# A change to a kernel

A Trainium2 kernel in raw Bass. Each change is traced through the code before it is run; then its result is given, and at the end why.

## The inputs

From the reference program:

~~~python
D_MODEL = 1024
BATCH = 1
SEQ = 512
DEPTH = 1
DEC_BATCH = 8
DEC_SEQ = 4
PAST_LEN = 4096
PAGE_SIZE = 128
RWKV_HEADS = 8
RWKV_HEAD_DIM = 64
RWKV_WIDTH = RWKV_HEADS * RWKV_HEAD_DIM
LORA_W = 64
LORA_A = 64
LORA_V = 32
LORA_G = 128
RWKV_SPLITS = (RWKV_WIDTH, 2 * RWKV_WIDTH, 3 * RWKV_WIDTH, 3 * RWKV_WIDTH + LORA_W, 3 * RWKV_WIDTH + LORA_W + LORA_A)
RWKV_COLS = 3 * RWKV_WIDTH + LORA_W + LORA_A + LORA_G
GN_EPS = RWKV_HEAD_DIM * 1e-5
CONV_WIDTH = 31
CONV_CH = 512
CONV_BUF = CONV_WIDTH - 1
N_MEM = 256
MEM_HEADS = 4
MEM_HEAD_DIM = 128
MEM_WIDTH = MEM_HEADS * MEM_HEAD_DIM
N_BRANCH = 3
OFF_GLU = RWKV_COLS
OFF_Q = OFF_GLU + 2 * CONV_CH
OFF_GATE = OFF_Q + MEM_WIDTH
IN_COLS = OFF_GATE + N_BRANCH * D_MODEL
N_EXPERTS = 128
TOP_K = 8
D_EXPERT = 256
D_SHARED = 256
ROUTED_SCALE = 2.5
MOE_BLOCK = 64
LN_EPS = 1e-5
ALPHA = (2 * DEPTH) ** 0.25
BETA = (8 * DEPTH) ** -0.25
kernel_name = 'rwkv7_conformer_memattn_moe_deepnorm_step'
~~~

The reference program's inputs, by name, type and shape:

~~~text
x_prompt: float32 [1, 512, 1024]
x_sample: float32 [8, 4, 1024]
state_wkv: float32 [1, 8, 8, 64, 64]
state_shift: float32 [1, 8, 1024]
state_conv: float32 [1, 8, 30, 512]
cache_mem_k: float32 [1, 8, 256, 4, 128]
cache_mem_v: float32 [1, 8, 256, 4, 128]
mem_prompt: float32 [1, 256, 1024]
w_in: float32 [1, 1024, 6400]
w_in_vmix: float32 [0, 1024, 32]
mu_shift: float32 [1, 1792]
mu_vmix: float32 [0, 32]
w0: float32 [1, 512]
w_up: float32 [1, 64, 512]
a0: float32 [1, 512]
a_up: float32 [1, 64, 512]
v0: float32 [0, 512]
v_up: float32 [0, 32, 512]
g_up: float32 [1, 128, 512]
k_k: float32 [1, 512]
k_a: float32 [1, 512]
r_k: float32 [1, 8, 64]
lnx_g: float32 [1, 512]
lnx_b: float32 [1, 512]
w_o_a: float32 [1, 512, 1024]
conv_w: float32 [1, 31, 512]
conv_b: float32 [1, 512]
cn_g: float32 [1, 512]
cn_b: float32 [1, 512]
w_o_b: float32 [1, 512, 1024]
w_mem_kv: float32 [1, 1024, 1024]
w_o_c: float32 [1, 512, 1024]
w_out: float32 [1, 1024, 1024]
ln1_g: float32 [1, 1024]
ln1_b: float32 [1, 1024]
ln2_g: float32 [1, 1024]
ln2_b: float32 [1, 1024]
w_router: float32 [1, 1024, 128]
b_router: float32 [1, 128]
w_e1: float32 [1, 128, 1024, 256]
w_e3: float32 [1, 128, 1024, 256]
w_e2: float32 [1, 128, 256, 1024]
w_s1: float32 [1, 1024, 256]
w_s3: float32 [1, 1024, 256]
w_s2: float32 [1, 256, 1024]
~~~

## The kernel

This version passes the check below. Parts that the changes do not touch are left out, as marked.

~~~python
from contextlib import ExitStack
import concourse.bass as bass
from concourse import mybir
F32 = mybir.dt.float32
U32 = mybir.dt.uint32
I32 = mybir.dt.int32
ALU = mybir.AluOpType
ACT = mybir.ActivationFunctionType
AX = mybir.AxisListType
ds = bass.ds
P = 128
D = 1024
KD = D // P
SEQ, BS, TS = 512, 8, 4
SB = TS + 1
NS = BS * SB
NT = SEQ + NS
# ... lines 18 to 40 left out
TILES = [(i * P, P) for i in range(SEQ // P)] + [(SEQ, NS)]
NTT = len(TILES)
# ... lines 43 to 70 left out
        self.arena = self.sb("arena", [P, ARENA])
# ... lines 72 to 89 left out
    def sem(self, name):
        if name not in self.sems:
            self.sems[name] = self.nc.alloc_semaphore(name=name)
        return self.sems[name]
# ... lines 94 to 116 left out
def stage_load(nc, m, io):
# ... lines 118 to 130 left out
    for i, (c0, n) in enumerate(TILES):
        for g in range(2):
            groups.append((s_x[i], 16 if i < NTT - 1 else 16 * (1 + TS), n,
                           [xtok[0:n, i, (4 * g + k) * P:(4 * g + k + 1) * P] for k in range(4)],
                           xT[:, 4 * g:4 * g + 4, c0:c0 + n]))
# ... lines 136 to 327 left out
    up, down, before = m.at(O_UP, KW, SEQ), m.at(O_DOWN, KW, SEQ), cum
# ... lines 329 to 337 left out
    sem = m.sem
# ... lines 339 to 965 left out
    up, down, before = m.at(O_UP, KW, SEQ), m.at(O_DOWN, KW, SEQ), m.at(O_BEFORE, KW, NT)
# ... lines 967 to 983 left out
    sem = m.sem
# ... lines 985 to 1234 left out
    sem = m.sem
# ... lines 1236 to 1238 left out
    I = KD // 2
# ... lines 1240 to 1489 left out
O_HT = O_MERGED + KD * NT
O_INFO = O_HT + KD * NT
O_LN = O_INFO + NTT * NEP * 3
assert O_PLACE + NTT * NEP <= O_MERGED and O_LN + 2 * D <= O_TOP
O_SACT = O_MERGED
O_SSAM = O_SACT + 2 * NT
O_SSIL = O_SSAM + 2 * BS * TS
THIRD = NT // 3
O_REST = O_PLACE + NTT * NEP
O_PICK = O_REST + NTT * NE
assert O_PICK + 3 * NE <= O_MERGED
O_SMALLS = O_LN + 2 * D
assert O_SMALLS + 8 * NTT + 32 <= O_TOP
O_OH = O_TOP + 2 * WEXP
O_GATES = O_OH + 2 * NTT * P
assert O_GATES + 4 <= ARENA
O_XG = 2 * WEXP
O_XTE = O_XG + 2 * D
assert O_XTE + 2 * KD * P <= O_WS[0]
O_YG = O_SSIL + 2 * THIRD
O_HE = O_YG + 2 * D
O_SE = O_HE + DE
O_HTE = O_SE + DE
assert O_HTE + DE <= O_HT
O_RES = O_XTE + 2 * KD * P
O_W2S = O_RES + NTT * D
assert O_W2S + 2 * D <= O_PLACE
ABSENT = 4096.0
MAX_ROUNDS = (BS * TS + SEQ + SLOTS - 1) // SLOTS
NP = NE // 2
EARLY_GROUPS = ((0, 0, 3), (0, 1, 7))
def mix_programs(m, io):
    merged, hT = m.at(O_MERGED, KD, NT), m.at(O_HT, KD, NT)
    wout, xr, z = m.at(O_WOUT, KD, D), m.at(O_XROWS, 2, D), m.at(O_LNZ, 2, D)
    lnp, junk, wr = m.at(O_LN, 2, D), m.at(O_JUNK, D), m.at(O_WR, KD, NE)
    ws = [m.at(o, KD, DE) for o in O_WS]
    sact, ssil = m.at(O_SACT, 2, NT), m.at(O_SSIL, 2, THIRD)
    ssam = m.at(O_SSAM, 2, BS * TS)
    stats, score = m.at(O_MSTAT, NTT, 8), m.at(O_SCORE, NTT, NE)
    place, info, bias = m.at(O_PLACE, NTT, NEP), m.at(O_INFO, NTT, NEP, 3), m.at(O_BR, NE)
    picked, counts, rest = m.at(O_OH, NTT, NE), m.at(O_OH + NTT * NE, NTT, NE), m.at(O_REST, NTT, NE)
    sel, rank, gated = (m.at(O_PICK + x * NE, NE) for x in range(3))
    top8, small = m.at(O_SMALLS, NTT, 8), m.at(O_SMALLS + 8 * NTT, 32)
    xg, yg = m.at(O_XG, 2, D), m.at(O_YG, 2, D)
    xt, onehot = m.at(O_XTE, 2, KD, P), m.at(O_OH, 2, NTT, 2, SLOTS)
    hid, sil, hidT, gates = m.at(O_HE, DE), m.at(O_SE, DE), m.at(O_HTE, 2, P), m.at(O_GATES, 4)
    weights = [m.at(o, 3, 2 * D) for o in O_WEXP]
    w13 = [w[:, 0:2, :].rearrange("p x (c n) -> p x c n", c=KD) for w in weights]
    w2 = [w[:, 2, :].rearrange("p (c n) -> p c n", c=2) for w in weights]
    sem = m.sem
    s_pick, s_pos = sem("experts_picked"), sem("queue_places")
    s_z, s_mean, s_sq = sem("z_product"), sem("z_mean"), sem("z_squares")
    s_var, s_dev, s_h = sem("z_variance"), sem("z_deviation"), sem("h_rows_ready")
    s_ht0, s_hc0, s_rt, s_rc = sem("h_turned"), sem("h_turned_copied"), sem("router_done"), sem("router_copied")
    s_sh, s_ss, s_sa = sem("shared_hidden"), sem("shared_silu"), sem("shared_act")
    s_oh, s_slot, s_idx = sem("one_hot_ready"), sem("slots_found"), sem("slot_indices_ready")
    s_in = [sem(f"rows_gathered_{v}") for v in range(2)]
    s_out = [sem(f"rows_scattered_{v}") for v in range(2)]
    s_t, s_xt = sem("pair_rows_turned"), sem("pair_rows_copied")
    s_gu, s_sil, s_hid = sem("pair_products"), sem("pair_silu"), sem("pair_hidden")
    s_ht, s_hc, s_y = sem("hidden_turned"), sem("hidden_copied"), sem("pair_output")
    s_yv, s_ya = sem("output_scaled_vector"), sem("output_scaled_scalar")
    s_w13 = [sem(f"expert_w13_{v}") for v in range(2)]
    s_w2 = [sem(f"expert_w2_{v}") for v in range(2)]
    s_rounds = sem("rounds_known")
    S = SLOTS
    p_slot, p_turn, p_gu, p_ht, p_y = m.ps[0], m.ps[1:3], m.ps[3], m.ps[4], m.ps[5:7]
    def z_bank(i, h):
        n = TILES[i][1]
        at = HD * h if n <= HD else 0
        return m.ps[2 * (i % 2) + h][at:at + n, :]
    def rounds(eng):
        eng.wait_ge(s_rounds, 1)
        return eng.value_load(m.rounds[0:1, 0:1], min_val=1, max_val=MAX_ROUNDS)
    def sync(sp):
        sp.wait_ge(sem("x_again_1"), 16)
        for e in (2, 3):
            prefetch_expert(sp, m, io, e)
        for i, (c0, n) in enumerate(TILES):
            if i == NTT - 1:
                sp.wait_ge(s_z, NTT)
# ... lines 1571 to 1577 stand in the diff
        def load(r, done, v, e):
            sp.wait_ge(s_gu, NP * r + done + 1)
            for t in range(2):
                load_w13(sp, m, io, e + t, 2 * v + t, s_w13[v])
            sp.wait_ge(s_y, NP * r + done + 1)
            for t in range(2):
                load_w2(sp, m, io, e + t, 2 * v + t, s_w2[v])
        with sp.Fori(0, count) as r:
            with sp.Fori(0, NP // 2 - 1) as i:
                for v in range(2):
                    load(r, 2 * i + v, v, 4 * i + 4 + 2 * v)
            with sp.If(r < count - 1):
                for v in range(2):
                    load(r, NP - 2 + v, v, 2 * v)
        res, w2s = m.at(O_RES, NTT, D), m.at(O_W2S, 2, D)
        for i, (c0, n) in enumerate(TILES[:-1]):
            sp.dma_start(res[:, i, :], io["h_rows"][c0:c0 + n, :]).then_inc(sem("h_rows_back"), 16)
        for t in range(TS):
            sp.dma_start(res[t:BS * TS:TS, NTT - 1, :], io["h_rows"][SEQ + 1 + t:NT:SB, :]).then_inc(sem("h_rows_back"), 16)
        sp.dma_start(w2s, io["w_s2"][0].rearrange("(k p) n -> p k n", p=P)).then_inc(sem("shared_down_loaded"), 16)
    def gpsimd(pool):
        pool.memset(score[:, NTT - 1, :], 1.0).then_inc(sem("score_zeroed"), 1)
        for x, name in enumerate(("ln1_g", "ln1_b")):
            pool.dma_start(lnp[:, x, :], io[name][0:1, :].to_broadcast([P, D]))\
                .then_inc(sem("ln1_loaded"), 16)
        pool.wait_ge(sem("tile_merged"), KD)
        for i, (c0, n) in enumerate(TILES):
            if i >= 2:
                pool.wait_ge(s_mean, i - 1)
            if i < NTT - 1:
                pool.dma_start(xr[:, i % 2, :], io["x_prompt"][0, c0:c0 + n, :]).then_inc(sem(f"x_again_{i}"), 16)
            else:
                pool.dma_start(xr[0:NS:SB, i % 2, :], io["state_shift"][0]).then_inc(sem(f"x_again_{i}"), 16)
                for t in range(TS):
                    pool.dma_start(xr[1 + t:NS:SB, i % 2, :], io["x_sample"][:, t, :]).then_inc(sem(f"x_again_{i}"), 16)
        pool.wait_ge(s_mean, NTT)
        pool.wait_ge(sem("h_rows_out_0"), 32)
        for v in range(2):
            pool.dma_start(xg[:, v, :], io["x_prompt"][0, 0:P, :]).then_inc(s_out[v], 16)
        for v in range(2):
            pool.wait_ge(s_out[v], 16)
        pool.wait_ge(sem("h_rows_out_0"), 48)
        pool.wait_ge(sem("h_rows_out_1"), 32)
        def gather(g, v, w):
            pool.wait_ge(s_idx, g + 2)
            pool.wait_ge(s_t, g + 1)
            pool.sem_inc(sem("gathers_begun"), 1)
            pool.indirect_dma_start(xg[:, v, :], None, io["h_rows"][:, :],
                                    bass.IndirectOffsetOnAxis(ap=m.index[:, w, 0:1], axis=0),
                                    bounds_check=NT - 1, oob_is_err=False).then_inc(s_in[v], 16)
        pool.sem_inc(s_t, 2)
        for n in range(AHEAD):
            gather(n, n, n)
        count = rounds(pool)
        with pool.Fori(0, count) as r:
            with pool.Fori(0, NP // 4) as i:
                for u in range(4):
                    n = 4 * i + u
                    gather(NP * r + n + AHEAD, u % 2, (u + AHEAD) % 4)
                    pool.wait_ge(s_yv, NP * r + n + 2)
                    pool.wait_ge(s_ya, NP * r + n + 2)
                    pool.sem_inc(sem("scatters_begun"), 1)
                    pool.indirect_dma_start(io["routed_rows"][:, :],
                                            bass.IndirectOffsetOnAxis(ap=m.index[:, u, 1:2], axis=0),
                                            yg[:, u % 2, :], None,
                                            bounds_check=NT * TOPK - 1, oob_is_err=False).then_inc(s_out[u % 2], 16)
    def tensor(pe):
        def product(i, ks):
            c0, n = TILES[i]
            if i >= 2 and ks[0] == 0:
                pe.wait_ge(s_mean, i - 1)
            for k in ks:
                if i == 0:
                    pe.wait_ge(sem("tile_merged"), k + 1)
                for h in range(2):
                    mm = pe.matmul(z_bank(i, h), merged[:, k, c0:c0 + n], wout[:, k, h * 512:(h + 1) * 512],
                                   start=(k == 0), stop=(k == KD - 1))
            if ks[-1] == KD - 1:
                mm.then_inc(s_z, 1)
        def turn_h(i):
            c0, n = TILES[i]
            pe.wait_ge(s_h, i + 1)
            if i >= 1:
                pe.wait_ge(s_hc0, i)
            for k in range(KD):
                mm = pe.transpose(m.ps[4 + k // 4][:, (k % 4) * n:(k % 4 + 1) * n], z[0:n, i % 2, k * P:(k + 1) * P],
                                  m.ident[0:n, 0:n])
            mm.then_inc(s_ht0, 1)
        def route(i):
            c0, n = TILES[i]
            pe.wait_ge(s_hc0, i + 1)
            if i >= 2:
                pe.wait_ge(s_rc, i - 1)
            for k in range(KD):
                mm = pe.matmul(m.ps[6 + i % 2][0:n, 0:NE], hT[:, k, c0:c0 + n], wr[:, k, :], start=(k == 0), stop=(k == KD - 1))
            mm.then_inc(s_rt, 1)
        def shared_half(x, j, first, bank):
            for k in range(KD):
                mm = pe.matmul(m.ps[bank][:, x * THIRD:(x + 1) * THIRD], ws[x][:, k, j * P:(j + 1) * P],
                               m.arena[:, ds(first + O_HT + k * NT, THIRD)], start=(k == 0), stop=(k == KD - 1))
            return mm
        def shared(x, g):
            j, third, bank = EARLY_GROUPS[g]
            mm = shared_half(x, j, third * THIRD, bank)
            if x == 1:
                mm.then_inc(s_sh, 1)
        def shared_late(j, first, done):
            pe.wait_ge(s_sa, done)
            shared_half(0, j, first, 7)
            shared_half(1, j, first, 7).then_inc(s_sh, 1)
        def find_slots(g, n, v):
            pe.wait_ge(s_oh, g + 1)
            pe.wait_ge(s_idx, g + 1)
            for i in range(NTT):
                mm = pe.matmul(p_slot[:, 0:6], onehot[:, v, i].rearrange("p e s -> p (e s)"),
                               info[:, i, ds(2 * n, 2), :].rearrange("p e x -> p (e x)"), start=(i == 0), stop=(i == NTT - 1))
            mm.then_inc(s_slot, 1)
        def turn(v):
            for c in range(KD):
                mm = pe.transpose(p_turn[c // 4][:, (c % 4) * P:(c % 4 + 1) * P], xg[:, v, c::KD], m.ident[:, :])
            mm.then_inc(s_t, 1)
        first, second = range(KD // 2), range(KD // 2, KD)
        pe.wait_ge(sem("w_out_loaded"), 32)
        product(0, range(KD))
        product(1, range(KD))
        turn_h(0)
        pe.wait_ge(sem("router_loaded"), 16)
        for i in range(2, NTT):
            product(i, first)
            route(i - 2)
            product(i, second)
            turn_h(i - 1)
        route(NTT - 2)
        pe.wait_ge(sem("shared_loaded"), 32)
        pe.wait_ge(s_mean, NTT - 1)
        shared(0, 0)
        turn_h(NTT - 1)
        route(NTT - 1)
        shared(1, 0)
        pe.wait_ge(s_hc0, NTT)
        pe.wait_ge(s_pick, 4)
        pe.matmul(m.ps[4][:, :], m.upper[:, 0, :], picked[:, 0:4, :].rearrange("p a n -> p (a n)"), start=True, stop=False)
        pe.matmul(m.ps[4][:, :], m.ones[:, :], counts[:, 0:4, :].rearrange("p a n -> p (a n)"), start=False, stop=True)\
          .then_inc(s_pos, 1)
        pe.wait_ge(s_pick, NTT)
        pe.matmul(m.ps[5][:, 0:NE], m.upper[:, 0, :], picked[:, 4, :], start=True, stop=False)
        pe.matmul(m.ps[5][:, 0:NE], m.ones[:, :], counts[:, 4, :], start=False, stop=True)
        pe.matmul(m.ps[5][:, NE:2 * NE], m.ones[:, :], counts[:, 4, :], start=True, stop=False)
# ... lines 1726 to 1735 stand in the diff
        pe.wait_ge(s_sa, 1)
        with pe.Fori(0, count) as r:
            with pe.Fori(0, NP // 2) as i:
                for v in range(2):
                    n = 2 * i + v
                    pe.wait_ge(s_w13[v], (64 * NP // 2) * r + 64 * i + 64)
                    pe.wait_ge(s_xt, NP * r + n + 1)
                    for c in range(KD):
                        for t in range(2):
                            mm = pe.matmul(p_gu[t * S:(t + 1) * S, :], xt[:, v, c, t * S:(t + 1) * S],
                                           w13[2 * v + t][:, :, c, :], start=(c == 0), stop=(c == KD - 1))
                    mm.then_inc(s_gu, 1)
                    pe.wait_ge(s_in[1 - v], (16 * NP // 2) * r + 16 * i + 16 * v + 16)
                    turn(1 - v)
                    pe.wait_ge(s_hid, NP * r + n + 1)
                    for j in range(2):
                        mm = pe.transpose(p_ht[:, j * P:(j + 1) * P], hid[:, j::2], m.ident[:, :])
                    mm.then_inc(s_ht, 1)
                    find_slots(NP * r + n + AHEAD, n + AHEAD, v)
                    pe.wait_ge(s_w2[v], (32 * NP // 2) * r + 32 * i + 32)
                    pe.wait_ge(s_hc, NP * r + n + 1)
                    pe.wait_ge(s_yv, NP * r + n + 1)
                    pe.wait_ge(s_ya, NP * r + n + 1)
                    for j in range(2):
                        for h in range(2):
                            for t in range(2):
                                mm = pe.matmul(p_y[h][t * S:(t + 1) * S, :], hidT[:, j, t * S:(t + 1) * S],
                                               w2[2 * v + t][:, j, h * 512:(h + 1) * 512], start=(j == 0), stop=(j == 1))
                    mm.then_inc(s_y, 1)
                    if v == 0:
                        with pe.If((NP // 2) * r + i < 3):
                            shared_late(1, i * THIRD, i + 2)
                    else:
                        with pe.If((NP // 2) * r + i < 4):
                            with pe.If(i > 2):
                                shared_late(0, 2 * THIRD, 5)
    def scalar(act):
        def square(i):
            n = TILES[i][1]
            act.wait_ge(s_mean, i + 1)
            act.activation(junk[0:n, :], z[0:n, i % 2, :], ACT.Square, bias=stats[0:n, i, 3:4], accum_out=stats[0:n, i, 4:5])\
               .then_inc(s_sq, 1)
        def root(i):
            n = TILES[i][1]
            act.wait_ge(s_var, i + 1)
            act.activation(stats[0:n, i, 6:7], stats[0:n, i, 5:6], ACT.Sqrt).then_inc(s_dev, 1)
        def copy_h(i):
            c0, n = TILES[i]
            act.wait_ge(s_ht0, i + 1)
            for g in range(2):
                last = act.activation(hT[:, 4 * g:4 * g + 4, c0:c0 + n],
                                      m.ps[4 + g][:, 0:4 * n].rearrange("p (k n) -> p k n", k=4), ACT.Copy)
            last.then_inc(s_hc0, 1)
        def scores(i):
            n = TILES[i][1]
            act.wait_ge(s_rt, i + 1)
            act.activation(score[0:n, i, :], m.ps[6 + i % 2][0:n, 0:NE], ACT.Sigmoid).then_inc(s_rc, 1)
        def copy_turned(g, v):
            act.wait_ge(s_t, g + 3)
            for x in range(2):
                last = act.activation(xt[:, v, 4 * x:4 * x + 4, :], p_turn[x][:, :].rearrange("p (c s) -> p c s", c=4), ACT.Copy)
            last.then_inc(s_xt, 1)
        for i in range(NTT):
            if i >= 2:
                scores(i - 2)
            if i >= 1:
                copy_h(i - 1)
# ... lines 1803 to 1808 stand in the diff
            act.wait_ge(s_sh, g + 1)
            act.activation(ssil[:, g % 2, :], m.ps[bank][:, 0:THIRD], ACT.Silu).then_inc(s_ss, 1)
        shared_gate(0, 3)
        act.sem_inc(s_ya, 1)
        copy_turned(0, 0)
        shared_gate(1, 7)
        count = rounds(act)
        with act.Fori(0, count) as r:
            with act.Fori(0, NP // 4) as i:
                for u in range(4):
                    n = 4 * i + u
                    act.wait_ge(s_gu, NP * r + n + 1)
                    act.activation(sil, p_gu[:, 0:DE], ACT.Silu).then_inc(s_sil, 1)
                    copy_turned(NP * r + n + 1, 1 - u % 2)
                    act.wait_ge(s_y, NP * r + n + 1)
                    act.wait_ge(s_out[u % 2], (16 * NP // 2) * r + 32 * i + 16 * (u // 2) + 16)
                    act.activation(yg[:, u % 2, 512:D], p_y[1][:, :], ACT.Copy, scale=gates[:, u:u + 1]).then_inc(s_ya, 1)
                    if u == 0:
                        with act.If((NP // 4) * r + i < 2):
                            act.wait_ge(s_sh, 2 * i + 3)
                            act.activation(ssil[:, 0, :], m.ps[7][:, 0:THIRD], ACT.Silu).then_inc(s_ss, 1)
                    if u == 2:
                        with act.If((NP // 4) * r + i < 1):
                            shared_gate(3, 7)
                    if u == 3:
                        with act.If((NP // 4) * r + i < 2):
                            with act.If(i > 0):
                                shared_gate(5, 7)
    def vector(dve):
        slot5 = m.slot[:, 0:S].rearrange("p (a e s) -> p a e s", a=1, e=1).to_broadcast([P, NTT, 2, S])
        def one_hot(n, v):
            at = place[:, :, ds(2 * n, 2)].rearrange("p a (e o) -> p a e o", o=1).to_broadcast([P, NTT, 2, S])
            dve.tensor_tensor(onehot[:, v], slot5, at, ALU.is_equal).then_inc(s_oh, 1)
        def slots_out(g, w):
            dve.wait_ge(s_slot, g + 1)
            for t in range(2):
                rows = slice(t * S, (t + 1) * S)
                dve.tensor_copy(gates[rows, w:w + 1], p_slot[rows, 3 * t + 2:3 * t + 3])
                last = dve.tensor_scalar(m.index[rows, w, :], p_slot[rows, 3 * t:3 * t + 2], FAR, None, ALU.add)
            last.then_inc(s_idx, 1)
        def shared_product(g, j, cols, bank):
            dve.wait_ge(s_ss, g + 1)
            dve.tensor_tensor(sact[:, j, cols], m.ps[bank][:, THIRD:2 * THIRD], ssil[:, g % 2, :], ALU.mult).then_inc(s_sa, 1)
        def third(x):
            return slice(x * THIRD, (x + 1) * THIRD)
        den, scale, rows8 = small[:, 0:NTT], small[:, 8:8 + NTT], small[:, 16:16 + NTT]
        def mean(i):
            n = TILES[i][1]
            x, zi, st = xr[0:n, i % 2, :], z[0:n, i % 2, :], stats[0:n, i, :]
            dve.wait_ge(s_z, i + 1)
            dve.wait_ge(sem(f"x_again_{i}"), 16 if i < NTT - 1 else 16 * (1 + TS))
            if i >= 2:
                dve.wait_ge(sem(f"h_rows_out_{i % 2}"), 16 * (i // 2))
                dve.wait_ge(s_ht0, i - 1)
            for h in range(2):
                cols = slice(h * 512, (h + 1) * 512)
                dve.scalar_tensor_tensor(out=zi[:, cols], in0=x[:, cols], scalar=ALPHA, in1=z_bank(i, h),
                                         op0=ALU.mult, op1=ALU.add, accum_out=st[:, h:h + 1])
            dve.drain()
            dve.tensor_tensor(st[:, 2:3], st[:, 0:1], st[:, 1:2], ALU.add)
            dve.drain()
            dve.tensor_scalar(st[:, 3:4], st[:, 2:3], -1.0 / D, None, ALU.mult).then_inc(s_mean, 1)
        def norm(i):
            n = TILES[i][1]
            zi, st = z[0:n, i % 2, :], stats[0:n, i, :]
            dve.wait_ge(s_sq, i + 1)
            dve.tensor_scalar(st[:, 5:6], st[:, 4:5], 1.0 / D, LN_EPS, ALU.mult, ALU.add).then_inc(s_var, 1)
            dve.scalar_tensor_tensor(out=zi, in0=zi, scalar=st[:, 3:4], in1=lnp[0:n, 0, :], op0=ALU.add, op1=ALU.mult)
            dve.wait_ge(s_dev, i + 1)
            dve.reciprocal(st[:, 7:8], st[:, 6:7])
            dve.drain()
            dve.scalar_tensor_tensor(out=zi, in0=zi, scalar=st[:, 7:8], in1=lnp[0:n, 1, :], op0=ALU.mult, op1=ALU.add)\
               .then_inc(s_h, 1)
        def pick(i):
            dve.wait_ge(s_rc, i + 1)
            dve.tensor_tensor(sel, score[:, i, :], bias, ALU.add)
            dve.drain()
            dve.max(top8[:, i, :], sel)
            dve.drain()
            dve.match_replace(rest[:, i, :], top8[:, i, :], sel, -1e30)
# ... lines 1889 to 2029 left out
def stage_combine(nc, m, io):
# ... lines 2031 to 2034 left out
    sem = m.sem
# ... lines 2036 to 2039 left out
    with nc.Block() as block:
        @block.sync
        def _(sp):
            routed = io["routed_rows"].rearrange("(t k) d -> t k d", k=TOPK)
            for i, (c0, n) in enumerate(TILES[:-1]):
                for x in range(2):
                    sp.dma_start(part[i][:, 4 * x:4 * x + 4, :], routed[c0:c0 + n, 4 * x:4 * x + 4, :])\
# ... lines 2047 to 2053 left out
            for i, (c0, n) in enumerate(TILES):
                sp.wait_ge(s_y, i + 1)
                if i < NTT - 1:
                    sp.dma_start(io["out_y_p"][0, c0:c0 + n, :], z[:, i, :]).then_inc(sem("outputs_written"), 16)
# ... lines 2058 to 2122 left out
            dve.wait_ge(sem("ln2_loaded"), 32)
# ... lines 2124 to 2158 left out
def build(nc):
    io = {n: nc.dram_tensor(f"in_{n}", s, F32, kind="ExternalInput").ap() for n, s in SHAPES.items()}
# ... lines 2161 to 2163 left out
    io["h_rows"] = nc.dram_tensor("h_rows", (NT, D), F32, kind="Internal").ap()
# ... lines 2165 to 2180 left out
~~~

## The check

Each version is built for the chip and then run in the instruction-level simulator with its race detector on. The run must end, and the outputs must be finite and agree with the reference within bounds. A version can fail by a data race, a semaphore race, a deadlock, NaN or inf, wrong values, a read of memory that it has not written, or a refusal by the build. The simulator fills memory that was never written with NaN and refuses most reads of bytes that still belong to an earlier tile.

## Change 1, to the kernel above

~~~diff
--- before.py
+++ after.py
@@ -1571,7 +1571,8 @@
                 for e in (0, 1):
                     prefetch_expert(sp, m, io, e)
             sp.wait_ge(s_h, i + 1)
-            sp.dma_start(io["h_rows"][c0:c0 + n, :], z[0:n, i % 2, :]).then_inc(sem(f"h_rows_out_{i % 2}"), 16)
+            if i < NTT - 1:
+                sp.dma_start(io["h_rows"][c0:c0 + n, :], z[0:n, i % 2, :]).then_inc(sem(f"h_rows_out_{i % 2}"), 16)
         for x, name in enumerate(("ln2_g", "ln2_b")):
             sp.dma_start(lnp[:, x, :], io[name][0:1, :].to_broadcast([P, D])).then_inc(sem("ln2_loaded"), 16)
         count = rounds(sp)
@@ -1726,10 +1727,10 @@
         pe.matmul(m.ps[5][:, NE:2 * NE], m.ones[:, :], picked[:, 4, :], start=False, stop=True).then_inc(s_pos, 1)
         pe.wait_ge(s_mean, NTT)
         pe.wait_ge(s_rc, NTT - 1)
+        find_slots(0, 0, 0)
         shared(0, 1)
-        find_slots(0, 0, 0)
+        find_slots(1, 1, 1)
         shared(1, 1)
-        find_slots(1, 1, 1)
         count = rounds(pe)
         pe.wait_ge(s_in[0], 16)
         turn(0)
@@ -1803,6 +1804,9 @@
             square(i)
             root(i)
         scores(NTT - 2)
+        act.wait_ge(s_h, NTT)
+        act.dma_start(io["h_rows"][TILES[-1][0]:NT, :], z[0:TILES[-1][1], (NTT - 1) % 2, :])\
+           .then_inc(sem(f"h_rows_out_{(NTT - 1) % 2}"), 16)
         copy_h(NTT - 1)
         scores(NTT - 1)
         def shared_gate(g, bank):
~~~

### Trace

1. The diff, hunk by hunk.
   - SP: the store of `z` to `h_rows` is skipped for i = NTT-1 = 4; `wait_ge(s_h, i + 1)` stays. It touches `h_rows_out_0`.
   - PE: `find_slots(0,0,0)` moves ahead of `shared(0,1)`, and `find_slots(1,1,1)` ahead of `shared(1,1)`. This touches `m.ps[0]`, bank 7, `s_oh`, `s_idx`, `s_slot` and `s_sh`.
   - ACT: after `scores(3)` come a wait for `s_h` ≥ 5 and the store of tile 4, incrementing `h_rows_out_0`; `copy_h(4)` follows.

2. Shape and engine of the new store. NS = 8·5 = 40, NT = 552 and TILES[-1] = (512, 40). The destination is rows 512..551, the source `z[0:40, 0, :]`, both 40 by 1024 in F32. This is the slice SP used for i = 4. The Trainium skill's page "DMA: Bandwidth & Descriptors" allows plain copies from ACT as HWDGE. Neither cast nor PSUM operand is involved.

3. Can the store read unfinished `z`? `norm(4)` puts `.then_inc(s_h, 1)` on its last write of `zi`. ACT waits for 5, so all of slot 0 is final.

4. Can increments from two queues mix on `h_rows_out_0`? SP stores tiles 0 and 2 for 16 + 16. `mean(2)` waits for 16, when only store 0 can exist, since store 2 needs `s_h` ≥ 3. `mean(4)` waits for 32, needing both stores complete. The ACT store needs `norm(4)`, hence `mean(4)`, so it begins with the count at 32 and ends at 48. Pool's first wait for 32 follows `s_mean` ≥ 5 and is already met by stores 0 and 2; its wait for 48 requires all three. No partial count substitutes for another store. `h_rows_out_1` stays with SP stores 1 and 3, total 32.

5. Does any reader of `h_rows` lose its order? `gather(0,0,0)` comes after Pool's wait for 48. SP's final `res` loads include rows of tile 4. SP first passes `load`, with `s_gu` ≥ 1 and more; `s_gu` needs `xt`, therefore `turn(0)`, `s_in[0]` and the gather after 48. The data has landed before `res` reads it, without relying on queue order. SP's `ln2` load writes `lnp`, protected by the retained `s_h` wait, since `norm(4)` has finished reading it.

6. Does the ACT wait close a cycle? `norm(4)` needs `s_sq` = 5 and `s_dev` = 5; `square(4)` and `root(4)` are issued earlier in ACT's loop. `mean(4)` needs two SP stores, PE's `product(4)` and earlier turns. `pick(3)` could stand before `norm(4)`, yet it needs only `scores(3)`, which also precedes the wait. `pick(4)` cannot precede `norm(4)`, because its score needs `turn_h(4)`, itself waiting for `s_h` = 5. `copy_h(4)` already depended on that same value through `s_ht0`. No cycle.

7. PE banks. `find_slots` writes `m.ps[0]`; `z_bank(4,h)` used banks 0 and 1, and `s_mean` ≥ 5 precedes it. `shared(·,1)` uses bank 7, last read by `scores(3)`, closed by `s_rc` ≥ 4. Its halves occupy columns 0..183 and 184..367. The second half's start clears written-bits of a completed group, not its data. `find_slots(1)` between them goes to bank 0. It waits for `s_idx` ≥ 2, so `slots_out(0)` has read bank 0 before it is overwritten.

8. Can `find_slots(1)` now deadlock, since `shared(1,1)` stands behind it? The DVE sequence is left out. The danger is `shared_product(1)` before `slots_out(0)` or `one_hot(1)`. The ACT lines settle this: `shared_gate(1,7)` follows `copy_turned(0,0)`, which waits for `s_t` = 3. That needs `turn(0)`, which on PE followed `find_slots(1)` before the change too, hence `s_oh` = 2 and `s_idx` = 2. Were `shared_product(1)` earlier on DVE, the passing version would already have formed the cycle. So both signals precede it. `shared_product(0)` needs `shared(1,0)`, still ahead of all this. `find_slots(0)` likewise needs nothing from group 1.

9. Inputs of the delayed product: `hT` columns 184..367 and `ws` remain inputs of shared work, and the next waits of `turn(0)` still lie after it. `s_sh` goes 1 then 2 in the same order, so ACT's gates match. `find_slots(0)` still waits for `s_oh` ≥ 1 and `s_idx` ≥ 1, so its inputs are ordered as before.

10. Weighing: no fault follows from the printed lines. The riskiest new access is the ACT read of `z` and write of `h_rows` beside later gathers; Pool's wait for `h_rows_out_0` ≥ 48 closes it. Residual doubt lies in omitted DVE lines that may reuse `z` storage. The forecast is a pass.

Verdict before the run: it passes the check (chance of passing: 88 in 100).

### Result

The version passed the check. It also gave the right result on a Trainium2 chip.

## Why change 1 passed

A near version failed with a data race:

~~~text
RaceCondition: Single-core race (core 0)
READ(arena) without proper synchronization with prior op WRITE(arena) that updates ln2_loaded to 16, but this READ only waited on ln2_loaded >= 0. The prior op is SDMA packets on HWDGE queue of SP (qSPDynamicHW) engines 0,1,2,3,4,5,6,7,8,9,10,11,12,13,14,15 (#169 on engine 0).
Prior Instruction I-2462 :  SP DMACopy out=[dt.float32@arena_set+36230:[[51976, 128], [1, 1024]]] in=[dt.float32@in_ln2_g_set:[[0, 128], [1, 1024]]] queue=qSPDynamicHW mode=Copy oob_is_err=True cce_op=AluOpType.bypass single_packet=False ant_dge_precooked=True  update:S[ln2_loaded]+=16
[cut]
~~~

From that version to this one:

~~~diff
--- before.py
+++ after.py
@@ -1571,6 +1571,6 @@
                 for e in (0, 1):
                     prefetch_expert(sp, m, io, e)
-            else:
-                sp.wait_ge(s_h, i + 1)
+            sp.wait_ge(s_h, i + 1)
+            if i < NTT - 1:
                 sp.dma_start(io["h_rows"][c0:c0 + n, :], z[0:n, i % 2, :]).then_inc(sem(f"h_rows_out_{i % 2}"), 16)
         for x, name in enumerate(("ln2_g", "ln2_b")):
~~~

The easiest break is on SP. Before the change, the SP iteration for i = 4 did two things that matter here: it stored tile 4, and it held SP at `sp.wait_ge(s_h, i + 1)`. The store moves to ACT, but that wait must stay. The next SP lines load `ln2_g` and `ln2_b` into `lnp`, the same bytes that hold `ln1_g` and `ln1_b`. `norm(4)` reads `lnp[0:n, 0, :]` and `lnp[0:n, 1, :]`, and its second read carries the increment of `s_h` to 5. SP's wait for 5 therefore puts both reads before the overwrite.

The near version had the wait only under `else:`, so the branch for i = NTT-1 skipped it and SP's last wait on `s_h` was for 4. The `ln2_g` load could then be issued while `norm(4)` had yet to read `lnp`. The message names that load, I-2462, which "updates ln2_loaded to 16", against a READ that waited only on `ln2_loaded >= 0`. The cut message does not name the reader. The restored wait adds only `s_h` ≥ 5, the signal of `norm(4)`'s last read of `lnp`, and with it the version passes, so the reader is taken to be `norm(4)`.

The deciding rule is from the code and the message: a load that reuses a buffer must be ordered after its last reader, here by SP's wait for `s_h` ≥ 5.

ACT's store is ordered too: `s_h` ≥ 5 precedes it, and Pool waits for `h_rows_out_0` ≥ 48 before the gathers.

The trace in hindsight. The forecast was right. Step 5 decided it: it says the `ln2` load into `lnp` is protected by the retained `s_h` wait, which is exactly what the near version lacked. Steps 3, 4 and 6 close the moved store: `s_h` reaches 5 at its last write, `h_rows_out_0` goes 16, 32, 48, and `square(4)` and `root(4)` precede ACT's wait. Step 8 infers the left-out DVE order from the earlier version finishing, and step 6 reasons over unseen `pick` placement. Step 10 left open whether omitted DVE lines reuse `z`; the pass and the chip's right result show no such fault in these runs. Step 10 ranked the gathers as the riskiest place, above the `lnp` overwrite that the near version broke.

To carry over. When a DMA moves to another queue, check what the wait in front of it also protected on the old queue, such as a later load that reuses a buffer. Keep that wait even if its store is gone.
